# A change to a kernel

A Trainium2 kernel in raw Bass. Each change is traced through the code before it is run; then its result is given, and at the end why.

## The inputs

From the reference program:

~~~python
D_MODEL = 1024
BATCH = 1
SEQ = 512
DEPTH = 1
CTX_LEN = 256
GRID_W = 64
HG_HEADS = 8
HG_DK = 128
HG_DV = 128
HG_WK = HG_HEADS * HG_DK
HG_WV = HG_HEADS * HG_DV
HG_CHUNK = 32
RT_HEADS = 8
RT_DK = D_MODEL // RT_HEADS
RT_DV = 2 * D_MODEL // RT_HEADS
RT_WK = RT_HEADS * RT_DK
RT_WV = RT_HEADS * RT_DV
RT_CHUNK = 64
ROPE_BASE = 10000.0
D_FF = ((8 * D_MODEL // 3 + 255) // 256) * 256
EPS = 1e-6
GN_EPS = 1e-5
_SPLIT_SIZES = (HG_WK, HG_WK, HG_WK, HG_WV, HG_WV, RT_WK, RT_WK, RT_WV, RT_WV, D_MODEL, D_MODEL)
D_IN = sum(_SPLIT_SIZES)
_SPLIT_POINTS = tuple(int(v) for v in np.cumsum(_SPLIT_SIZES)[:-1])
kernel_name = "hybrid_hgrn2_retention_dit_block"
_drawn_inputs = setup_inputs
def setup_inputs(seed: int = 0) -> dict:
    key = jax.random.key(seed)
    ks = jax.random.split(key, 24)
    f32 = jnp.float32
    def nrm(k, shape, scale):
        return jax.random.normal(k, shape, f32) * scale
    gamma = 1.0 - 2.0 ** (-5.0 - jnp.arange(RT_HEADS, dtype=f32))
    theta0 = jnp.log(gamma) - jnp.log1p(-gamma)
    return {
        "x": nrm(ks[0], (BATCH, SEQ, D_MODEL), 1.0),
        "c": nrm(ks[1], (BATCH, D_MODEL), 1.0),
        "ctx": nrm(ks[2], (BATCH, CTX_LEN, D_MODEL), 1.0),
        "c_ctx": nrm(ks[3], (D_MODEL,), 1.0),
        "w_mod": nrm(ks[4], (DEPTH, D_MODEL, 6 * D_MODEL), 0.5 * D_MODEL ** -0.5),
        "b_mod": nrm(ks[5], (DEPTH, 6 * D_MODEL), 0.02),
        "norm1_w": 1.0 + nrm(ks[6], (DEPTH, D_MODEL), 0.02),
        "norm2_w": 1.0 + nrm(ks[7], (DEPTH, D_MODEL), 0.02),
        "w_in": nrm(ks[8], (DEPTH, D_MODEL, D_IN), D_MODEL ** -0.5),
        "hg_lb_fwd": nrm(ks[9], (DEPTH + 1, HG_WK), 0.1),
        "hg_lb_bwd": nrm(ks[10], (DEPTH + 1, HG_WK), 0.1),
        "hg_norm_w": 1.0 + nrm(ks[11], (DEPTH, HG_WV), 0.02),
        "rt_theta_fwd": theta0 + nrm(ks[12], (DEPTH, RT_HEADS), 0.1),
        "rt_theta_bwd": theta0 + nrm(ks[13], (DEPTH, RT_HEADS), 0.1),
        "w_proj_hgrn": nrm(ks[14], (DEPTH, HG_WV, D_MODEL), HG_WV ** -0.5),
        "w_proj_ret": nrm(ks[15], (DEPTH, RT_WV, D_MODEL), RT_WV ** -0.5),
        "w_out": nrm(ks[16], (DEPTH, D_MODEL, D_MODEL), D_MODEL ** -0.5),
        "w_ffn_gate": nrm(ks[17], (DEPTH, D_MODEL, D_FF), D_MODEL ** -0.5),
        "w_ffn_up": nrm(ks[18], (DEPTH, D_MODEL, D_FF), D_MODEL ** -0.5),
        "w_ffn_down": nrm(ks[19], (DEPTH, D_FF, D_MODEL), D_FF ** -0.5),
        "final_norm_w": 1.0 + nrm(ks[20], (D_MODEL,), 0.02),
    }
def setup_inputs(seed=0):
    import zlib
    import numpy as np
    out = dict(_drawn_inputs(seed))
    spreads = {}
    factors = {'norm1_w': 8.0,
     'norm2_w': 8.0,
     'hg_lb_fwd': 8.0,
     'hg_lb_bwd': 8.0,
     'hg_norm_w': 8.0,
     'final_norm_w': 2.949}
    for name, (base, spread) in spreads.items():
        noise = np.random.default_rng([zlib.crc32(name.encode()), seed]).standard_normal(out[name].shape)
        drawn = base * np.exp(spread * noise) if base else spread * noise
        out[name] = __import__('jax').numpy.asarray(drawn.astype(out[name].dtype))
    for name, factor in factors.items():
        out[name] = (out[name] * factor).astype(out[name].dtype)
    return out
~~~

## The kernel

This version passes the check below. Parts that the changes do not touch are left out, as marked.

~~~python
from contextlib import ExitStack
import numpy as np
import concourse.bass as bass
from concourse import mybir
F32 = mybir.dt.float32
F32R = mybir.dt.float32r
F16 = mybir.dt.float16
U8 = mybir.dt.uint8
ACT = mybir.ActivationFunctionType
ALU = mybir.AluOpType
P = 128
D = 1024
KT = D // P
L = 512
LC = 256
NT, NC = L // P, LC // P
H = 8
DK = 128
GRID_W = 64
D_FF = 2816
FT = D_FF // P
EPS, GN_EPS = 1e-6, 1e-5
QSCALE = DK ** -0.5
COL = dict(hq=0, hf_f=1024, hf_b=2048, hi=3072, hg=4096, rq=5120, rk=6144, rv=7168, rg=9216, ga=11264, gb=12288)
PC, PCC, PN1, PN2, PFN, PHG, PLF, PLB, PBM = 0, 8, 16, 24, 32, 40, 48, 64, 80
LBF, OMF, LBB, OMB, HGN, LGF, LGB, WC = 0, 1, 2, 3, 4, 5, 6, 7
HPN = 11
SLABS = {
    "rg0": (COL["rg"], 256, 0, False), "rg1": (COL["rg"], 256, 1, False), "g": (COL["hg"], 128, 0, False),
    "f": (COL["hf_f"], 128, 0, True), "b": (COL["hf_b"], 128, 0, True), "q": (COL["hq"], 128, 0, False),
    "v": (COL["hi"], 128, 0, True), "rk": (COL["rk"], 128, 0, True), "rv0": (COL["rv"], 256, 0, True),
    "rv1": (COL["rv"], 256, 1, True), "rq": (COL["rq"], 128, 0, False),
}
PROJ = {"pa": range(8), "pb0": range(4), "pb1": range(4, 8)}
NSLAB = len(SLABS) + len(PROJ)
HALVES = [64, 32, 16, 8, 4, 2, 1]
MOD_AFTER = {"q": 0, "rk": 1, "rg0": 2, "rq": 3}
STEPS = [
    "hstat'", "f.a", "rmean'", "f.b", "rcent'", "hnorm'", "f.d", "f.c", "f.e", "rvar'",
    "b.a", "b.b", "rnorm'", "b.d", "b.c", "b.e", "hp", "q.a", "q.b", "q.d", "pa'", "gates",
    "strip", "v.a", "v.b", "v.d", "mod0", "v.c", "v.e", "prep0", "pb0'", "Tv",
    "rk.a", "prep1", "mul0", "rk.b", "rk.d", "rk.c", "rk.e", "job0", "prep2", "mul1",
    "pb1'", "job1", "KVc", "prep3", "mul2", "post1", "rv0.a", "mod1", "job2", "prep4", "mul3", "post2", "rv0.b", "rv0.d", "rv0.c", "rv0.e",
    "job3", "prep5", "mul4", "post3", "Trv0", "rg0.a", "job4", "prep6", "mul5", "post4", "rg0.b", "rg0.d", "rv1.a",
    "job5", "prep7", "mul6", "post5", "rv1.b", "rv1.d", "mod2", "rv1.c", "rv1.e", "job6", "mul7",
    "rq.a", "job7", "mul8", "post6", "prep9", "post7", "rq.b", "rq.d", "Trv1", "rg1.a", "job8", "prep10", "mul9", "post8",
    "rg1.b", "rg1.d", "job9", "rkT", "mul10", "mod3", "g.a", "job10", "KVf", "rKV", "prep11", "g.b", "g.d", "KVb", "mul11",
    "att0", "att1", "av0", "att2", "av1", "att3", "av2", "hgo", "av3", "rstate",
]
PHASES = {
    "first": [s for s in STEPS if s[-1] != "'"],
    "loop": STEPS,
    "last": [s for s in STEPS if s[-1] == "'"],
}
def bank_uses():
    def uses(step):
        name, _, part = step.rstrip("'").partition(".")
        if part == "a":
            return [(name, "gemm")]
        if part == "c":
            return [(name + ".ctx", 2)]
        if name[:3] == "mod":
            return [(name + ".ctx", 2)]
        if name in PROJ:
            return [(f"{name[:2]}{n}", "gemm") for n in PROJ[name]]
        if name in ("Tv", "Trv0", "Trv1"):
            return [(name, "mix"), (name + "c", 2)]
        if name[:3] in ("job", "KVc", "KVf", "KVb", "rkT", "rKV", "att") or name in ("hstat", "rmean", "rvar"):
            return [(name, "mix")]
        return {"hgo": [("ho", 5)], "rstate": [("ro0", 6), ("ro1", 7)]}.get(name, [])
    bank, late, n_of = {}, set(), {"gemm": 0, "mix": 0}
    for step in STEPS:
        for name, kind in uses(step):
            if kind in n_of:
# ... lines 75 to 78 left out
            if step[-1] == "'":
                late.add(name)
    per = {b: sum(x == b for x in bank.values()) for b in range(8)}
    place = {}
    for phase, steps in PHASES.items():
        n = {b: 0 if phase == "first" else -sum(bank[x] == b for x in late) for b in range(8)}
        place[phase] = {"ho": 0, "ro0": 0, "ro1": 0}
        for step in steps:
            for name, _ in uses(step):
                place[phase][name] = n[bank[name]] + (per[bank[name]] if name in late else 0)
                n[bank[name]] += 1
    return bank, place, per
def slab_order():
    order = {}
    for phase, steps in PHASES.items():
        n = 0 if phase == "first" else -len(PROJ)
        order[phase] = {}
        for step in steps:
            name, _, part = step.rstrip("'").partition(".")
            if part == "a" or name in PROJ:
                order[phase][name] = n
                n += 1
    return order
def constants():
# ... lines 103 to 107 left out
    masks.append(np.eye(P, dtype=bool))
# ... lines 109 to 116 left out
    return {
        "k_ident": np.eye(P, dtype=np.float32),
        "k_masks": np.stack(masks, axis=1).reshape(P, 8 * P).astype(np.float32),
        "k_first": np.tile((pos % P != 0).astype(np.float32), (P, 1)),
# ... lines 121 to 124 left out
        "k_tpos": np.tile((pos + 1).astype(np.float16), (P, 1)),
        "k_spos": np.concatenate([LC - 1 - s, s], axis=1).astype(np.float32),
    }
def build(nc, a, out):
    bank_of, places, per = bank_uses()
    slabs = slab_order()
    with ExitStack() as top:
        def sem(name):
            return top.enter_context(nc.semaphore(name))
        begun = []
        def sem_from_1(name):
            begun.append(sem(name))
            return begun[-1]
        def after(eng, s, n):
            eng.wait_ge(s, n + 1)
        def sb(stack, name, shape, dt=F32):
            return stack.enter_context(nc.sbuf_tensor(name, shape, dt))
        psum = [top.enter_context(nc.psum_tensor(f"bank{i}", [P, 512], F32)) for i in range(8)]
        def bank(i):
            return psum[i][:, :]
        def at(name):
            return bank(bank_of[name])[:, 0:LC if name.endswith(".ctx") else L]
# ... lines 147 to 149 left out
        heads = sb(top, "heads", [P, H, HPN])
        modt = sb(top, "modt", [P, 48, 2])
        eps = sb(top, "eps", [P, 2])
# ... lines 153 to 166 left out
        def kp(tile, n=P):
            return tile[:, :].rearrange("p (k n) -> p k n", n=n)
        def load_slab(sp, slot, src, n, s):
            if s is not None:
                sp.wait_ge(lo_done, s + 1)
            sp.dma_start(kp(raw[slot], n), src).then_inc(w_landed[slot], 16)
        def split_hi(act, half, slot):
            act.wait_ge(w_landed[slot], half * 16 + 16)
            act.activation(whi[slot][:, :], raw[slot][:, :], ACT.Copy).then_inc(hi_done, 1)
        def split_lo(pool, s, slot):
            pool.wait_ge(hi_done, s + 1)
            pool.tensor_tensor(wlo[slot][:, :], raw[slot][:, :], whi[slot][:, :].bitcast(F32),
                               ALU.subtract).then_inc(lo_done, 1)
        def passes(pe, dst, slot, col, pair, pick, start, stop):
            cols = slice(col, col + P)
            pe.matmul(dst, whi[slot][:, cols], pick(pair[0]), start=start, stop=False)
            pe.matmul(dst, whi[slot][:, cols], pick(pair[1]), start=False, stop=False)
            return pe.matmul(dst, wlo[slot][:, cols], pick(pair[0]), start=False, stop=stop)
        full = [sem(f"full{i}") for i in range(8)]
        free = [sem_from_1(f"free{i}") for i in range(8)]
# ... lines 187 to 193 left out
        hsq_ready, hrs_ready, hy_done = sem("hsq_ready"), sem("hrs_ready"), sem("hy_done")
# ... lines 195 to 203 left out
        with ExitStack() as main:
            hc = [sb(main, n, [P, KT, LC], F32R) for n in ("hc_hi", "hc_lo")]
            masks = sb(main, "masks", [P, 8 * P], U8)
            first = sb(main, "first", [P, L])
# ... lines 208 to 212 left out
            with ExitStack() as st:
# ... lines 214 to 226 left out
                MOD_BANK = (1, 6, 7, 0)
# ... lines 228 to 237 left out
                with nc.Block() as block:
                    @block.sync
                    def _(sp):
                        def row(lo, n, src):
                            sp.dma_start(rows[lo:lo + n, :], src).then_inc(rows_in, 16)
# ... lines 243 to 266 left out
                            col, _, tile, _ = SLABS[list(slabs["first"])[slot]]
# ... lines 268 to 270 left out
                    def _(pool):
                        pool.memset(acc[0][:, :, :], 0.0).then_inc(slots_ready, 1)
                        pool.memset(acc[1][:, :, :], 0.0).then_inc(lo_done, 1)
                        pool.memset(ones[:, :], 1.0).then_inc(lo_done, 1)
                        for s in begun:
                            pool.nop().then_inc(s, 1)
                        for slot in range(2):
                            split_lo(pool, slot, slot)
                        for k in range(KT):
                            pool.wait_ge(hx_hi_done, k + 1)
                            pool.tensor_tensor(hx[1][:, k, :], u[k % 2][:, 0:L], hx[0][:, k, :].bitcast(F32), ALU.subtract).then_inc(u_split_lo, 1)
# ... lines 282 to 341 left out
                    def _(dve):
# ... lines 343 to 368 left out
                        dve.tensor_tensor(tmp[3][:, 0:8], chan[:, PLF:PLF + 8], chan[:, PLF + 8:PLF + 16], ALU.subtract)
                        dve.tensor_tensor(tmp[3][:, 8:16], chan[:, PLB:PLB + 8], chan[:, PLB + 8:PLB + 16], ALU.subtract).then_inc(lbs, 1)
                        dve.wait_ge(rstd_ready, 1)
                        for t in range(NT + NC):
# ... lines 373 to 383 left out
                        for k in range(KT):
# ... lines 385 to 387 left out
                            dve.drain()
                            dve.tensor_tensor(hc[1][:, k, :], u[k % 2][:, L:L + LC], hc[0][:, k, :].bitcast(F32), ALU.subtract).then_inc(u_split, 1)
                        dve.wait_ge(const_in, 16 * 11)
                        dve.tensor_copy(masks[:, :], masks_f[:, :])
            with ExitStack() as st:
                mraw = sb(st, "mraw", [P, KT, P])
                hp = sb(st, "hp", [P, HPN])
                q, kf, kb, bf, bb = [sb(st, n, [P, L]) for n in ("q", "kf", "kb", "bf", "bb")]
                kfc, kbc, gfc, gbc = [sb(st, n, [P, LC]) for n in ("kfc", "kbc", "gfc", "gbc")]
                vT = sb(st, "vT", [P, L + LC])
                v = sb(st, "v", [P, NT + NC, P])
                E = [sb(st, f"E{i}", [P, 2 * L]) for i in range(2)]
                att = sb(st, "att", [P, L])
                kTc = sb(st, "kTc", [P, 4, P])
# ... lines 402 to 404 left out
                rq, rk = sb(st, "rq", [P, L]), sb(st, "rk", [P, L])
# ... lines 406 to 408 left out
                strip = sb(st, "strip", [P, 7 * P])
# ... lines 410 to 413 left out
                EXPS = {0: 0, 1: 1, 2: 2, 3: 3, 4: 4, 5: 5, 6: 6, 7: 7, 9: 8, 10: 9, 11: 10}
                ARGS = {0: 0, 1: 1, 2: 2, 3: 3, 4: 4, 5: 5, 6: 6, 7: 7, 9: 8, 10: 9}
                NJ = 12
                def of(h, k, n):
                    number, late, _ = h
                    return number * k + (n - k * late)
                def wait_full(eng, name, h):
                    eng.wait_ge(full[bank_of[name]], of(h, per[bank_of[name]], places[h[2]][name] + 1))
                def wait_free(pe, name, h, *copied):
                    need = {bank_of[name]: places[h[2]][name]}
                    for other in copied:
                        need[bank_of[other]] = max(need.get(bank_of[other], -99), places[h[2]][other] + 1)
                    for b, n in need.items():
                        after(pe, free[b], of(h, per[b], n))
                def wait_emptied(eng, name, h):
                    after(eng, free[bank_of[name]], of(h, per[bank_of[name]], places[h[2]][name] + 1))
                def over_heads(eng, work):
                    work(0, "first")
                    with eng.Fori(1, H) as h:
                        work(h, "loop")
                    work(H, "last")
                def head_of(i, phase, step):
                    return (i, int(step[-1] == "'"), phase)
                def halves(t, h):
                    return t.rearrange("p (b s h) -> p b s h", s=2, h=h)
                def chunks(t):
                    return t.rearrange("p (c t) -> p c t", t=P)
                with nc.Block() as block:
# ... lines 442 to 467 left out
                        def work(i, phase):
                            for name, n in slabs[phase].items():
                                if phase != "first" or n >= 2:
                                    split_lo(pool, i * NSLAB + n, n % 2)
                                if name in MOD_AFTER:
                                    pool.wait_ge(mraw_in, i * 64 + (16 * MOD_AFTER[name] + 16))
                                    pool.tensor_tensor(mraw[:, :, :], mraw[:, :, :], silu_c[:, 0:KT].unsqueeze(2).to_broadcast([P, KT, P]), ALU.mult)
                                    for k in (4, 2, 1):
                                        pool.drain()
                                        m = pool.tensor_tensor(mraw[:, 0:k, :], mraw[:, 0:k, :], mraw[:, k:2 * k, :], ALU.add)
                                    m.then_inc(mraw_summed, 1)
# ... lines 479 to 482 left out
                    def _(pe):
# ... lines 484 to 499 left out
                        def transposes(h, name, src, n, *copied):
                            wait_free(pe, name, h, *copied)
                            for t in range(n):
                                m = pe.transpose(at(name)[:, t * P:(t + 1) * P], src(t), ident[:, :])
                            m.then_inc(full[bank_of[name]], 1)
                        def project(h, i, name, ys):
                            s = slabs[h[2]][name]
                            pe.wait_ge(lo_done, i * NSLAB + (s + 3))
                            for j, n in enumerate(PROJ[name]):
                                dst = f"{name[:2]}{n}"
                                wait_free(pe, dst, h)
                                for k, yt in enumerate(ys):
                                    m = passes(pe, at(dst), s % 2, k * 512 + j * P, y, lambda t: t[:, yt, :], k == 0, k == len(ys) - 1)
                                m.then_inc(full[bank_of[dst]], 1)
                        def head(pass_n, phase):
                            for step in PHASES[phase]:
# ... lines 516 to 602 left out
                                elif name == "rmean":
                                    pe.wait_ge(rsum_ready, of(h, 2, 1))
                                    wait_free(pe, name, h)
                                    pe.matmul(at(name), ones[:, 0:P], att[:, :], start=True, stop=True).then_inc(full[bank_of[name]], 1)
                                elif name == "rvar":
                                    pe.wait_ge(rsum_ready, of(h, 2, 2))
                                    wait_free(pe, name, h)
                                    pe.matmul(at(name), ones[:, 0:P], rk[:, :], start=True, stop=True).then_inc(full[bank_of[name]], 1)
                                elif name == "pa":
                                    pe.wait_ge(hy_done, of(h, 1, 1))
                                    project(h, pass_n, "pa", [0])
                                elif name in ("pb0", "pb1"):
                                    pe.wait_ge(ry_done, of(h, 1, 1))
                                    project(h, pass_n, name, [1, 2])
                        over_heads(pe, head)
                    @block.scalar
                    def _(act):
                        def head(pass_n, phase):
                            for step in PHASES[phase]:
# ... lines 622 to 624 left out
                                if step in ("rg0.d", "rg1.d", "g.d"):
                                    i = ("rg0", "rg1", "g").index(name)
                                    wait_full(act, name, h)
                                    if phase != "first":
                                        act.wait_ge(hy_done if name == "g" else ry_done, of(h, 1, 0))
                                    act.activation(gate[i][:, :], at(name), ACT.Silu).then_inc(free[bank_of[name]], 1)
                                elif step in ("f.d", "b.d"):
                                    wait_full(act, name, h)
                                    act.activation((bf if name == "f" else bb)[:, :], at(name), ACT.Sigmoid)
                                    act.activation((kf if name == "f" else kb)[:, :], at(name), ACT.Sigmoid, scale=-1.0).then_inc(free[bank_of[name]], 1)
                                elif step in ("f.e", "b.e"):
                                    src = name + ".ctx"
                                    wait_full(act, src, h)
                                    act.activation((gfc if name == "f" else gbc)[:, :], at(src), ACT.Sigmoid)
                                    act.activation((kfc if name == "f" else kbc)[:, :], at(src), ACT.Sigmoid, scale=-1.0).then_inc(free[bank_of[src]], 1)
                                elif step == "gates":
                                    act.drain()
                                    act.wait_ge(hp_ready, of(h, 1, 1))
                                    for t, lb, om in ((gfc, LBF, OMF), (gbc, LBB, OMB), (bf, LBF, OMF), (bb, LBB, OMB)):
                                        m = act.activation(t[:, :], t[:, :], ACT.Ln, bias=hp[:, lb:lb + 1], scale=hp[:, om:om + 1])
                                    m.then_inc(ln_ready, 1)
                                elif step == "strip":
                                    act.wait_ge(strip_arg, of(h, 1, 1))
                                    act.activation(strip[:, :], strip[:, :], ACT.Exp).then_inc(strip_exp, 1)
                                elif step == "q.d":
                                    wait_full(act, name, h)
                                    if phase != "first":
                                        act.wait_ge(hy_done, of(h, 1, 0))
                                    act.activation(q[:, :], at(name), ACT.Copy, scale=QSCALE).then_inc(free[bank_of[name]], 1)
                                elif step in ("v.d", "rv0.d", "rv1.d"):
                                    wait_full(act, name, h)
                                    act.activation(vT[:, 0:L], at(name), ACT.Copy).then_inc(free[bank_of[name]], 1)
                                elif step in ("v.e", "rv0.e", "rv1.e"):
                                    wait_full(act, name + ".ctx", h)
                                    act.activation(vT[:, L:L + LC], at(name + ".ctx"), ACT.Copy).then_inc(free[bank_of[name + ".ctx"]], 1)
                                elif step == "rk.e":
                                    wait_full(act, "rk.ctx", h)
                                    act.activation(rkc[:, :], at("rk.ctx"), ACT.Copy).then_inc(free[bank_of["rk.ctx"]], 1)
                                elif step == "Tv":
                                    wait_full(act, "Tv", h)
                                    act.activation(v[:, 0:NT, :], chunks(at("Tv")), ACT.Copy).then_inc(free[bank_of["Tv"]], 1)
                                    wait_full(act, "Tvc", h)
                                    act.activation(v[:, NT:NT + NC, :], chunks(at("Tvc")[:, 0:LC]), ACT.Copy).then_inc(free[bank_of["Tvc"]], 1)
# ... lines 668 to 674 left out
                                elif name.startswith("prep"):
                                    j = int(name[4:])
                                    e = E[j % 2]
                                    if j in ARGS:
                                        act.wait_ge(args_ready, of(h, len(ARGS), ARGS[j] + 1))
                                    if j == 0:
                                        act.activation(e[:, 0:L], e[:, 0:L], ACT.Exp).then_inc(exp_done, 1)
                                    elif 1 <= j <= 7:
                                        act.activation(e[:, :], e[:, :], ACT.Exp).then_inc(exp_done, 1)
                                    elif j in (9, 10):
                                        act.activation(e[:, 0:L], (bf if j == 9 else bb)[:, :], ACT.Exp)
                                        act.activation(e[:, L:2 * L], e[:, L:2 * L], ACT.Exp).then_inc(exp_done, 1)
                                    elif j == 11:
                                        wait_full(act, "job9", h)
                                        act.activation(e[:, 0:L], tpos[:, :], ACT.Exp, scale=hp[:, LGF:LGF + 1])
                                        act.activation(e[:, L:2 * L], tpos[:, ::-1], ACT.Exp, scale=hp[:, LGB:LGB + 1]).then_inc(exp_done, 1)
                                elif step in ("job0", "job9", "job10"):
                                    wait_full(act, step, h)
# ... lines 693 to 704 left out
                                elif step == "hstat":
                                    wait_full(act, "ho", h)
                                    act.activation(E[0][:, 0:L], at("ho"), ACT.Square).then_inc(hsq_ready, 1)
                                elif step == "rmean":
                                    wait_full(act, "ro0", h)
                                    act.activation(ratt[0][:, :], at("ro0"), ACT.Copy).then_inc(free[6], 1)
                                    wait_full(act, "ro1", h)
                                    act.activation(ratt[1][:, :], at("ro1"), ACT.Copy).then_inc(free[7], 1)
                                elif step == "hnorm":
                                    wait_full(act, "hstat", h)
                                    act.activation(E[0][:, L:2 * L], at("hstat"), ACT.Ln, bias=eps[:, 0:1], scale=1.0 / P).then_inc(free[bank_of["hstat"]], 1)
                                    act.drain()
                                    act.activation(E[0][:, L:2 * L], E[0][:, L:2 * L], ACT.Exp, scale=-0.5).then_inc(hrs_ready, 1)
                                elif step == "rcent":
                                    wait_emptied(act, "rmean", h)
                                    act.activation(rk[:, :], ratt[0][:, :], ACT.Square)
                                    act.activation(rq[:, :], ratt[1][:, :], ACT.Square).then_inc(rsq_ready, 1)
                                elif step == "rnorm":
                                    wait_full(act, "rvar", h)
                                    act.activation(rq[:, :], at("rvar"), ACT.Ln, bias=eps[:, 1:2], scale=1.0 / (2 * P)).then_inc(free[bank_of["rvar"]], 1)
                                    act.drain()
                                    act.activation(rq[:, :], rq[:, :], ACT.Exp, scale=-0.5).then_inc(rrs_ready, 1)
                                last = None
                                if name in PROJ:
                                    last = f"{name[:2]}{PROJ[name][-1]}"
                                elif name in SLABS and part == ("e" if SLABS[name][3] else "d"):
                                    last = name + (".ctx" if part == "e" else "")
                                if last:
                                    s = slabs[phase][name] + 2
                                    wait_full(act, last, h)
                                    split_hi(act, pass_n * (NSLAB // 2) + s // 2, s % 2)
                        over_heads(act, head)
                    @block.vector
                    def _(dve):
                        def rope(h, name, dst, scale, ready):
                            wait_full(dve, name, h)
                            ps = at(name)
                            tmp = ratt[0]
                            dve.scalar_tensor_tensor(out=dst[:, :], in0=ps, scalar=scale, in1=cosT[:, :], op0=ALU.mult, op1=ALU.mult)
                            dve.scalar_tensor_tensor(out=tmp[64:P, :], in0=ps[0:64, :], scalar=scale, in1=sinT[0:64, :], op0=ALU.mult, op1=ALU.mult)
                            dve.scalar_tensor_tensor(out=tmp[0:64, :], in0=ps[64:P, :], scalar=scale, in1=sinT[64:P, :], op0=ALU.mult,
                                                     op1=ALU.mult).then_inc(free[bank_of[name]], 1)
                            dve.drain()
                            dve.tensor_tensor(dst[:, :], dst[:, :], tmp[:, :], ALU.add).then_inc(ready, 1)
                        def accumulate(h, name, tiles, dst):
                            for n in tiles:
                                wait_full(dve, f"{name}{n}", h)
                                dve.tensor_tensor(dst[:, n, :], dst[:, n, :], at(f"{name}{n}"), ALU.add).then_inc(free[bank_of[f"{name}{n}"]], 1)
                        def head(pass_n, phase):
                            for step in PHASES[phase]:
# ... lines 755 to 763 left out
                                elif step == "gates":
                                    dve.wait_ge(ln_ready, of(h, 1, 1))
                                    e = E[0]
                                    dve.memset(e[:, LC - 1:LC + 1], 0.0)
# ... lines 768 to 780 left out
                                elif name.startswith("prep"):
                                    j = int(name[4:])
                                    e = E[j % 2]
                                    if 1 <= j <= 7:
                                        if j >= 2:
                                            wait_full(dve, f"job{j - 2}", h)
                                        hh = HALVES[j - 1]
                                        nb = L // (2 * hh)
# ... lines 789 to 830 left out
                                elif name.startswith("post"):
# ... lines 832 to 835 left out
                                        dve.tensor_copy(att[:, :], at("job1")).then_inc(free[bank_of["job1"]], 1)
                                    else:
                                        mask = masks[:, (j - 1) * P:j * P].unsqueeze(1).to_broadcast([P, NT, P])
                                        dve.copy_predicated(chunks(att[:, :]), mask, chunks(at(f"job{j}"))).then_inc(free[bank_of[f"job{j}"]], 1)
                                elif step == "rk.d":
                                    rope(h, "rk", rk, 1.0, rk_ready)
# ... lines 842 to 858 left out
                                elif name.startswith("att"):
                                    i = int(name[3:])
                                    wait_full(dve, name, h)
                                    if i == 0:
                                        dve.wait_ge(strip_exp, of(h, 1, 1))
                                        dve.tensor_tensor(strip[:, 3 * P:4 * P], strip[:, 3 * P:4 * P], ident[:, :], ALU.add)
                                        dve.drain()
                                    if i >= 2:
                                        dve.wait_ge(rav_done, of(h, 4, i - 1))
                                    o = (3 - i) * P
                                    dve.tensor_tensor(ratt[i % 2][:, :], at(name), strip[:, o:o + L], ALU.mult).then_inc(free[bank_of[name]], 1)
                                elif step == "rmean":
                                    wait_emptied(dve, "ro0", h)
                                    wait_emptied(dve, "ro1", h)
                                    dve.tensor_tensor(att[:, :], ratt[0][:, :], ratt[1][:, :], ALU.add).then_inc(rsum_ready, 1)
                                elif step == "rvar":
                                    dve.wait_ge(rsq_ready, of(h, 1, 1))
                                    dve.tensor_tensor(rk[:, :], rk[:, :], rq[:, :], ALU.add).then_inc(rsum_ready, 1)
                                elif step == "rcent":
                                    wait_full(dve, "rmean", h)
                                    for e in range(2):
                                        m = dve.scalar_tensor_tensor(out=ratt[e][:, :], in0=at("rmean"), scalar=-1.0 / (2 * P), in1=ratt[e][:, :],
                                                                     op0=ALU.mult, op1=ALU.add)
                                    m.then_inc(free[bank_of["rmean"]], 1)
                                elif step == "hnorm":
                                    dve.wait_ge(hrs_ready, of(h, 1, 1))
                                    dve.tensor_tensor(q[:, :], at("ho"), E[0][:, L:2 * L], ALU.mult).then_inc(free[5], 1)
                                    dve.drain()
                                    dve.scalar_tensor_tensor(out=q[:, :], in0=q[:, :], scalar=hp[:, HGN:HGN + 1], in1=gate[2][:, :],
                                                             op0=ALU.mult, op1=ALU.mult)
                                    dve.drain()
                                    dve.tensor_copy(y[0][:, 0, :], q[:, :])
                                    dve.drain()
                                    dve.tensor_tensor(y[1][:, 0, :], q[:, :], y[0][:, 0, :].bitcast(F32), ALU.subtract).then_inc(hy_done, 1)
                                elif step == "rnorm":
                                    dve.wait_ge(rrs_ready, of(h, 1, 1))
                                    for e in range(2):
                                        dve.tensor_tensor(ratt[e][:, :], ratt[e][:, :], rq[:, :], ALU.mult)
                                    dve.drain()
                                    for e in range(2):
                                        dve.tensor_tensor(ratt[e][:, :], ratt[e][:, :], gate[e][:, :], ALU.mult)
# ... lines 900 to 902 left out
                                    dve.drain()
                                    for e in range(2):
                                        m = dve.tensor_tensor(y[1][:, 1 + e, :], ratt[e][:, :], y[0][:, 1 + e, :].bitcast(F32), ALU.subtract)
                                    m.then_inc(ry_done, 1)
                                elif name in PROJ:
                                    accumulate(h, name[:2], PROJ[name], acc[0] if name == "pa" else acc[1])
                                elif step == "hp":
                                    dve.tensor_copy(hp[:, :], heads[:, bass.ds(pass_n, 1), :].rearrange("p a n -> p (a n)")).then_inc(hp_ready, 1)
                        over_heads(dve, head)
        tail = top
        full, free = tail_full, tail_free
        x1 = sb(tail, "x1", [P, KT, L])
        sqsum, sq, sc2 = sb(tail, "sqsum", [P, L]), sb(tail, "sq", [P, L]), sb(tail, "sc2", [P, KT])
# ... lines 916 to 923 left out
        SW = S0 + 2 * KT
        SF = SW + KT
        SD = SF + 2 * FT
        BEFORE_DOWN = [4 + FT // 2] * 4 + [6, 6, 3, 2]
        def product(pe, b, n_before, s, slot, pair, made=None):
            pe.wait_ge(lo_done, s + 3)
            after(pe, free[b], n_before)
            for k in range(KT):
                if made is not None:
                    pe.wait_ge(made, k + 1)
                m = passes(pe, bank(b), slot, k * P, pair, lambda t: t[:, k, :], k == 0, k == KT - 1)
            m.then_inc(full[b], 1)
        def one(t, n):
            return t[:, bass.ds(n, 1), :].rearrange("p a n -> p (a n)")
# ... lines 938 to 943 left out
                def gate_slab(i, j):
                    col = (COL["ga"] if j < 2 else COL["gb"]) + (j % 2) * P
                    cols = slice(col, col + P) if isinstance(i, int) else bass.ds(i * (2 * P) + col, P)
                    load_slab(sp, j % 2, w_in[:, :, cols], P, i * 4 + (S0 + j))
# ... lines 948 to 968 left out
            def _(pool):
                with pool.Fori(0, (SD + FT - S0 - 2) // 2) as i:
                    for slot in range(2):
                        split_lo(pool, i * 2 + (S0 + 2 + slot), slot)
# ... lines 973 to 997 left out
                def down(k, slot, first_, last):
                    pe.wait_ge(lo_done, k + (SD + 3))
                    after(pe, g_done, k + 1)
                    for n in range(KT):
                        if first_:
                            after(pe, free[n], BEFORE_DOWN[n])
                        m = passes(pe, bank(n), slot, n * P, g, lambda t: t[:, k, :] if isinstance(k, int) else one(t, k), first_, last)
                        if last:
                            m.then_inc(full[n], 1)
                    if not last:
                        m.then_inc(down_used, 1)
# ... lines 1009 to 1046 left out
                def rstd(b, n):
                    act.wait_ge(full[b], n)
                    act.activation(sqsum[:, :], bank(b), ACT.Ln, bias=eps[:, 0:1], scale=1.0 / D).then_inc(free[b], 1)
                    act.drain()
                    act.activation(sqsum[:, :], sqsum[:, :], ACT.Exp, scale=-0.5).then_inc(tail_rstd, 1)
# ... lines 1052 to 1110 left out
                def split_hx(k):
                    dve.wait_ge(nu_ready, k + 1)
                    dve.scalar_tensor_tensor(out=hx[1][:, k, :], in0=nn[k % 4][:, :], scalar=modt[:, 24 + k, 0:1], in1=hx[0][:, k, :].bitcast(F32),
                                             op0=ALU.add, op1=ALU.subtract).then_inc(hx2_ready, 1)
# ... lines 1115 to 1152 left out
_INS = ["x", "c", "ctx", "c_ctx", "w_mod", "b_mod", "norm1_w", "norm2_w", "w_in", "hg_lb_fwd", "hg_lb_bwd", "hg_norm_w",
        "rt_theta_fwd", "rt_theta_bwd", "w_proj_hgrn", "w_proj_ret", "w_out", "w_ffn_gate", "w_ffn_up", "w_ffn_down", "final_norm_w"]
def kernel(**inputs):
# ... lines 1156 to 1163 left out
    for name, arr in host.items():
        arrays[f"in_{name}_dram"] = arr
        aps[name] = nc.dram_tensor(f"in_{name}_dram", arr.shape, _mybir.dt.from_np(arr.dtype), kind="ExternalInput").ap()
    out = nc.dram_tensor("out_0_dram", (1, L, D), F32, kind="ExternalOutput").ap()
# ... lines 1168 to 1171 left out
~~~

## The check

Each version is built for the chip and then run in the instruction-level simulator with its race detector on. The run must end, and the outputs must be finite and agree with the reference within bounds. A version can fail by a data race, a semaphore race, a deadlock, NaN or inf, wrong values, a read of memory that it has not written, or a refusal by the build. The simulator fills memory that was never written with NaN and refuses most reads of bytes that still belong to an earlier tile.

## Change 1, to the kernel above

~~~diff
--- before.py
+++ after.py
@@ -34,18 +34,18 @@
 PROJ = {"pa": range(8), "pb0": range(4), "pb1": range(4, 8)}
 NSLAB = len(SLABS) + len(PROJ)
 HALVES = [64, 32, 16, 8, 4, 2, 1]
-MOD_AFTER = {"q": 0, "rk": 1, "rg0": 2, "rq": 3}
+MOD_AFTER = {"q": 0, "rg0": 1, "rq": 2, "g": 3}
 STEPS = [
-    "hstat'", "f.a", "rmean'", "f.b", "rcent'", "hnorm'", "f.d", "f.c", "f.e", "rvar'",
-    "b.a", "b.b", "rnorm'", "b.d", "b.c", "b.e", "hp", "q.a", "q.b", "q.d", "pa'", "gates",
-    "strip", "v.a", "v.b", "v.d", "mod0", "v.c", "v.e", "prep0", "pb0'", "Tv",
-    "rk.a", "prep1", "mul0", "rk.b", "rk.d", "rk.c", "rk.e", "job0", "prep2", "mul1",
-    "pb1'", "job1", "KVc", "prep3", "mul2", "post1", "rv0.a", "mod1", "job2", "prep4", "mul3", "post2", "rv0.b", "rv0.d", "rv0.c", "rv0.e",
-    "job3", "prep5", "mul4", "post3", "Trv0", "rg0.a", "job4", "prep6", "mul5", "post4", "rg0.b", "rg0.d", "rv1.a",
-    "job5", "prep7", "mul6", "post5", "rv1.b", "rv1.d", "mod2", "rv1.c", "rv1.e", "job6", "mul7",
-    "rq.a", "job7", "mul8", "post6", "prep9", "post7", "rq.b", "rq.d", "Trv1", "rg1.a", "job8", "prep10", "mul9", "post8",
-    "rg1.b", "rg1.d", "job9", "rkT", "mul10", "mod3", "g.a", "job10", "KVf", "rKV", "prep11", "g.b", "g.d", "KVb", "mul11",
-    "att0", "att1", "av0", "att2", "av1", "att3", "av2", "hgo", "av3", "rstate",
+    "f.a", "hstat'", "rmean'", "f.b", "rcent'", "f.d", "f.c", "f.e", "rvar'",
+    "b.a", "b.b", "b.d", "b.c", "b.e", "hgn'", "hp", "lns'", "gates", "norms'",
+    "q.a", "q.b", "q.d", "v.a", "v.b", "v.d", "v.c", "v.e", "prep0", "Tv",
+    "rk.a", "prep1", "mul0", "mod0", "rk.b", "rk.d", "rk.c", "rk.e", "job0", "prep2", "mul1", "pa'", "job1", "KVc",
+    "prep3", "mul2", "post1", "pb0'", "strip", "job2", "prep4", "mul3", "post2", "rv0.a", "rv0.b", "rv0.d", "rv0.c", "rv0.e",
+    "job3", "prep5", "mul4", "post3", "pb1'", "Trv0", "job4", "prep6", "mul5", "post4", "rg0.a", "rg0.b", "rg0.d", "mod1",
+    "job5", "prep7", "mul6", "post5", "rv1.a", "rv1.b", "rv1.d", "rv1.c", "rv1.e", "job6", "mul7",
+    "rq.a", "job7", "mul8", "post6", "prep9", "post7", "rq.b", "rq.d", "mod2", "Trv1", "rg1.a", "job8", "prep10", "mul9", "post8",
+    "rg1.b", "rg1.d", "job9", "prep11", "rkT", "mul10", "mul11", "g.a", "job10", "KVf", "rKV", "g.b", "g.d",
+    "att0", "KVb", "att1", "av0", "att2", "av1", "att3", "av2", "hgo", "av3", "mod3", "rstate",
 ]
 PHASES = {
     "first": [s for s in STEPS if s[-1] != "'"],
@@ -65,7 +65,9 @@
             return [(f"{name[:2]}{n}", "gemm") for n in PROJ[name]]
         if name in ("Tv", "Trv0", "Trv1"):
             return [(name, "mix"), (name + "c", 2)]
-        if name[:3] in ("job", "KVc", "KVf", "KVb", "rkT", "rKV", "att") or name in ("hstat", "rmean", "rvar"):
+        if name == "hstat":
+            return [(name, 7)]
+        if name[:3] in ("job", "KVc", "KVf", "KVb", "rkT", "rKV", "att") or name in ("rmean", "rvar"):
             return [(name, "mix")]
         return {"hgo": [("ho", 5)], "rstate": [("ro0", 6), ("ro1", 7)]}.get(name, [])
     bank, late, n_of = {}, set(), {"gemm": 0, "mix": 0}
@@ -82,7 +84,7 @@
     place = {}
     for phase, steps in PHASES.items():
         n = {b: 0 if phase == "first" else -sum(bank[x] == b for x in late) for b in range(8)}
-        place[phase] = {"ho": 0, "ro0": 0, "ro1": 0}
+        place[phase] = {x: place["loop"][x] for x in ("ho", "ro0", "ro1")} if phase == "last" else {}
         for step in steps:
             for name, _ in uses(step):
                 place[phase][name] = n[bank[name]] + (per[bank[name]] if name in late else 0)
@@ -392,6 +394,7 @@
             with ExitStack() as st:
                 mraw = sb(st, "mraw", [P, KT, P])
                 hp = sb(st, "hp", [P, HPN])
+                hgn = sb(st, "hgn", [P, 1])
                 q, kf, kb, bf, bb = [sb(st, n, [P, L]) for n in ("q", "kf", "kb", "bf", "bb")]
                 kfc, kbc, gfc, gbc = [sb(st, n, [P, LC]) for n in ("kfc", "kbc", "gfc", "gbc")]
                 vT = sb(st, "vT", [P, L + LC])
@@ -648,8 +651,6 @@
                                     act.activation(strip[:, :], strip[:, :], ACT.Exp).then_inc(strip_exp, 1)
                                 elif step == "q.d":
                                     wait_full(act, name, h)
-                                    if phase != "first":
-                                        act.wait_ge(hy_done, of(h, 1, 0))
                                     act.activation(q[:, :], at(name), ACT.Copy, scale=QSCALE).then_inc(free[bank_of[name]], 1)
                                 elif step in ("v.d", "rv0.d", "rv1.d"):
                                     wait_full(act, name, h)
@@ -710,19 +711,18 @@
                                     act.activation(ratt[0][:, :], at("ro0"), ACT.Copy).then_inc(free[6], 1)
                                     wait_full(act, "ro1", h)
                                     act.activation(ratt[1][:, :], at("ro1"), ACT.Copy).then_inc(free[7], 1)
-                                elif step == "hnorm":
+                                elif step == "lns":
                                     wait_full(act, "hstat", h)
                                     act.activation(E[0][:, L:2 * L], at("hstat"), ACT.Ln, bias=eps[:, 0:1], scale=1.0 / P).then_inc(free[bank_of["hstat"]], 1)
-                                    act.drain()
-                                    act.activation(E[0][:, L:2 * L], E[0][:, L:2 * L], ACT.Exp, scale=-0.5).then_inc(hrs_ready, 1)
+                                    wait_full(act, "rvar", h)
+                                    act.activation(rq[:, :], at("rvar"), ACT.Ln, bias=eps[:, 1:2], scale=1.0 / (2 * P)).then_inc(free[bank_of["rvar"]], 1)
                                 elif step == "rcent":
                                     wait_emptied(act, "rmean", h)
                                     act.activation(rk[:, :], ratt[0][:, :], ACT.Square)
                                     act.activation(rq[:, :], ratt[1][:, :], ACT.Square).then_inc(rsq_ready, 1)
-                                elif step == "rnorm":
-                                    wait_full(act, "rvar", h)
-                                    act.activation(rq[:, :], at("rvar"), ACT.Ln, bias=eps[:, 1:2], scale=1.0 / (2 * P)).then_inc(free[bank_of["rvar"]], 1)
+                                elif step == "norms":
                                     act.drain()
+                                    act.activation(E[0][:, L:2 * L], E[0][:, L:2 * L], ACT.Exp, scale=-0.5).then_inc(hrs_ready, 1)
                                     act.activation(rq[:, :], rq[:, :], ACT.Exp, scale=-0.5).then_inc(rrs_ready, 1)
                                 last = None
                                 if name in PROJ:
@@ -880,17 +880,16 @@
                                         m = dve.scalar_tensor_tensor(out=ratt[e][:, :], in0=at("rmean"), scalar=-1.0 / (2 * P), in1=ratt[e][:, :],
                                                                      op0=ALU.mult, op1=ALU.add)
                                     m.then_inc(free[bank_of["rmean"]], 1)
-                                elif step == "hnorm":
+                                elif step == "norms":
+                                    hn = E[0][:, L:2 * L]
                                     dve.wait_ge(hrs_ready, of(h, 1, 1))
-                                    dve.tensor_tensor(q[:, :], at("ho"), E[0][:, L:2 * L], ALU.mult).then_inc(free[5], 1)
+                                    dve.tensor_tensor(hn, at("ho"), hn, ALU.mult).then_inc(free[5], 1)
                                     dve.drain()
-                                    dve.scalar_tensor_tensor(out=q[:, :], in0=q[:, :], scalar=hp[:, HGN:HGN + 1], in1=gate[2][:, :],
-                                                             op0=ALU.mult, op1=ALU.mult)
+                                    dve.scalar_tensor_tensor(out=hn, in0=hn, scalar=hgn[:, 0:1], in1=gate[2][:, :], op0=ALU.mult, op1=ALU.mult)
                                     dve.drain()
-                                    dve.tensor_copy(y[0][:, 0, :], q[:, :])
+                                    dve.tensor_copy(y[0][:, 0, :], hn)
                                     dve.drain()
-                                    dve.tensor_tensor(y[1][:, 0, :], q[:, :], y[0][:, 0, :].bitcast(F32), ALU.subtract).then_inc(hy_done, 1)
-                                elif step == "rnorm":
+                                    dve.tensor_tensor(y[1][:, 0, :], hn, y[0][:, 0, :].bitcast(F32), ALU.subtract).then_inc(hy_done, 1)
                                     dve.wait_ge(rrs_ready, of(h, 1, 1))
                                     for e in range(2):
                                         dve.tensor_tensor(ratt[e][:, :], ratt[e][:, :], rq[:, :], ALU.mult)
@@ -906,6 +905,8 @@
                                     m.then_inc(ry_done, 1)
                                 elif name in PROJ:
                                     accumulate(h, name[:2], PROJ[name], acc[0] if name == "pa" else acc[1])
+                                elif step == "hgn":
+                                    dve.tensor_copy(hgn[:, :], heads[:, bass.ds(pass_n + (-1), 1), HGN:HGN + 1].rearrange("p a n -> p (a n)"))
                                 elif step == "hp":
                                     dve.tensor_copy(hp[:, :], heads[:, bass.ds(pass_n, 1), :].rearrange("p a n -> p (a n)")).then_inc(hp_ready, 1)
                         over_heads(dve, head)
~~~

### Trace

**1. Hunks in order.**
- `MOD_AFTER`: the four modulation sums now follow slabs q, rg0, rq, g.
- `STEPS`: new order; `hnorm`/`rnorm` become `lns`/`norms`, and `hgn` is new. Slab order, bank rotation and engine order are all derived from it.
- `bank_uses`: `hstat` is pinned to PSUM bank 7 and leaves the mix rotation.
- `place`: `ho`, `ro0`, `ro1` start empty; "last" inherits the loop's values.
- `hgn`: new [P,1] SBUF tile.
- `q.d`: its `hy_done` wait is removed.
- ACT: `lns` does both Ln, `norms` does both Exp.
- DVE: `norms` works in `E[0][:, L:2*L]` instead of `q`, with `hgn` as scalar. `hgn` is copied from `heads` row `pass_n - 1`.

**2. Slab numbers.** First phase: f0 b1 q2 v3 rk4 rv0 5 rg0 6 rv1 7 rq8 rg1 9 g10, so 11 slabs. In the loop n starts at -3, and pass 1 begins at 14-3=11: f11 b12 q13 v14 rk15 pa16 pb0 17 rv0 18 pb1 19 rg0 20 rv1 21 rq22 rg1 23 g24. Pass 2 begins at 25. Pass 7 ends at 108, and the last phase has pa109, pb0 110, pb1 111. The sequence has no gap, and slots follow parity because 14 is even. ACT's `split_hi` points come in the order f.e, b.e, q.d, v.e, rk.e, pa, pb0, rv0.e, pb1, rg0.d, rv1.e, rq.d, rg1.d, g.d, the same order, so the `hi_done` counts match. `project` waits for `i*NSLAB + s + 3`, the slab count plus the two memset increments.

**3. Can the modulation sums deadlock?** Pool meets q, rg0, rq, g and waits for `mraw_in` of i*64+16, 32, 48, 64. Reloading `mraw` must follow PE's previous mod. mod0 stands after rk.a and before rg0; mod1 after rg0.d and before rv1.a; mod2 after rq.d, needing slabs only through rq; mod3 near the end, needing the sum made after g. At the next head's q, Pool has already split f, b and q, while PE's mod3 needs none of them. No cycle follows from the printed lines. SP's reload lines are left out.

**4. Bank 7 counts.** If bank 7 holds only `ro1` and `hstat` (the rotation lists are left out), `per[7]` = 2. First: `ro1` place 0. Loop: n starts at -1, `hstat` = -1+2 = 1, `ro1` = 0. Pass 1: `hstat` is absolute 1*2+1-2 = 1, and `ro1` is 2. Last: `hstat` is 16+1-2 = 15, and the inherited `ro1` place 0 gives 14. PE `hstat` in pass 1 waits for one release of bank 7. That is ACT's `ratt[1]` copy in `rmean`, which waits only for `ro1` and follows ACT's own `hstat` Square, which waits only for `ho`. ACT does not wait for PE's `hstat` until `lns`. PE then goes on to `rmean`, whose DVE sum needs the same two copies. No cycle, and no write lands on an unread `ro1`.

**5. Bank 5 is held longer, until `norms`.** Does a use before `norms` land there? With hstat removed, `rmean` and `rvar` take the rotation slots of the old `hstat` and `rmean`. Neither old slot could be bank 5: releasing `ho` depended on both old steps finishing, so the original would have stuck. f.a keeps its gemm place and preceded the same dependency. b.a also keeps its place, but the printed lines do not name its bank. That remains a small open point.

**6. Cross-engine waits around `lns`/`norms`.** ACT `lns` needs PE `rvar`, which needs DVE's second `rsum_ready`, which needs ACT `rcent`; all precede `lns`. DVE `gates` needs ACT `gates`, which needs DVE `hp`, and that comes earlier. DVE `norms` needs ACT `norms`, whose Exp operations follow a drain. For pass i, `of(h, 1, 1)` is i, the number of increments then made. The chain is acyclic.

**7. `E[0]` between `lns` and `norms`.** DVE `gates` clears columns 255 and 256 of `E[0]`, and prep0 takes the Exp of columns 0 to 511. `lns` and `norms` use 512 to 1023, so those accesses are disjoint. DVE's lines 768 to 780 are left out. PE `hstat` presumably reads the squares in 0 to 511 (its lines are left out); DVE `gates` waits for `ln_ready`, set after ACT passed `wait_full(act, "hstat", h)`, so that read is over. prep2's DVE arguments rewrite `E[0]` after `norms` on the same in-order queue. The in-place chain has `dve.drain()` between dependent operations, and its first operation takes only one PSUM input.

**8. `hgn` and `hp`.** In pass 1 `hgn` reads row 0, and in the last row 7: the head being finished. It is written before its read, with the drain after the first `norms` operation in between. The Trainium skill's page on VectorE warns that a same-engine read after write may be stale; here the drain and other operations intervene. Now `hp` is overwritten before `norms`: can ACT's prep11 still be reading it? DVE `rvar` waits for `rsq_ready`, raised by ACT `rcent` of this pass, and the PSUM page gives ScalarE's queue as strict FIFO. The previous prep11 has finished.

**9. Removed wait at `q.d`.** `norms` no longer touches `q`. Previous-head readers on DVE are behind DVE's `rcent`, and ACT passed `wait_emptied(act, "rmean", h)` before `q.d`. PE's `hgo` precedes the `ho` that ACT also awaited. The removed wait is covered.

**10. Other moved reads.** `gate[2]` is rewritten at g.d only after `hy_done`. `rk` and `rq` are rewritten by rope after `norms` on DVE, and PE's read of `rk` ended before `rrs_ready`. `vT` still goes Tv, rv0, Trv0, rv1, Trv1. prep11 moves ahead of job10, but `wait_full(act, "job9", h)` protects `E[1]` from mul9's reads. `exp_done` order stays 9, 10, 11. mul11 now precedes job10, KVf, rKV and KVb; its destination is left out. KVb moves behind att0 but still precedes hgo. `strip` moves before job2 and its consumer att0 still waits for `strip_exp`; its argument lines are left out.

**11. Weighing.** No fault is established. The riskiest new access is the normalisation inside `E[0][:, L:2*L]` with `gates` running between, closed by the column split at 512 and by `hrs_ready`; the early `hp` overwrite is closed by `rsq_ready`. What remains is the unseen destination of mul11, the strip arguments and b.a's bank, of which a data race or a deadlock would be the likeliest result. The forecast is a pass.

Verdict before the run: it passes the check (chance of passing: 77 in 100).

### Result

The version failed with a data race.

~~~text
RaceCondition: Single-core race (core 0)
WRITE(ratt0) without proper synchronization with prior op READ(ratt0) which is DVE instruction #187, but this WRITE is only synchronized with DVE instructions through #186.
Prior Instruction I-3061 : DVE TensorTensor out=[dt.float32r@y_lo_set+512:[[1536, 128], [1, 512]]] in=[dt.float32@ratt0_set:[[512, 128], [1, 512]], dt.float32@y_hi_set+512:[[1536, 128], [1, 512]]] op=AluOpType.subtract 
Current Instruction I-3093 : DVE TensorScalarPtr out=[dt.float32@ratt0_set+32768:[[512, 64], [1, 512]]] in=[dt.float32@bank0_set:[[512, 64], [1, 512]], 1, dt.float32@sinT_set:[[512, 64], [1, 512]]] op0=AluOpType.mult reverse0=False op1=AluOpType.mult reverse1=False apply_transpose=False is_tensor_scalar_addr=False is_scalar_tensor_tensor=True is_tensor_tensor_scan=False negate_second_output=False 
~~~

## Trying a fix

The current instruction I-3093 is rope's first write to `tmp[64:P, :]` for `rk.d`, with `tmp = ratt[0]`. It is ordered only after DVE instructions through #186. The prior read, I-3061, is DVE #187: the `e = 0` subtract into `y[1][:, 1 + e, :]` at the end of `norms`, behind its last drain. Before the change, `rnorm` preceded `hp`; DVE `gates` waited for `ln_ready`, which ACT raises after `hp_ready`, itself raised by a DVE copy behind that subtract. Change 1's `STEPS` order puts `norms'` after `gates`, so that round trip no longer covers its reads. A repair must retire them before rope overwrites `ratt0`. A drain after `ry_done` covers both subtracts for every later DVE step; the other reads in `norms` already have a drain behind them.

~~~diff
--- before.py
+++ after.py
@@ -904,4 +904,5 @@
                                         m = dve.tensor_tensor(y[1][:, 1 + e, :], ratt[e][:, :], y[0][:, 1 + e, :].bitcast(F32), ALU.subtract)
                                     m.then_inc(ry_done, 1)
+                                    dve.drain()
                                 elif name in PROJ:
                                     accumulate(h, name[:2], PROJ[name], acc[0] if name == "pa" else acc[1])
~~~

The drain completes both final subtracts before DVE reaches `rk.d`, so rope's write follows the read of `ratt0`. It changes no semaphore count, bank place or allocation, and the subtracts wait for nothing later, so it adds no deadlock. The remaining risk is another fault in the reordered loop that this race hid, chiefly the left-out writes of `mul11` and the strip arguments. The first head has already run past its version of those steps. Chance of passing: 84 in 100.

The patched version passed the check.

The run confirms that the message's race is gone and no other appeared; the patched version was not run on a chip. The one-line drain after `ry_done` cures the fault with real DVE order and keeps the whole change. Just ahead of `rope`'s first write to `tmp` would be another place.

## Why change 1 failed

The rule is read from the message and the repair: a DVE write counts as ordered only behind DVE instructions that a drain or semaphore chain covers. The old order had a second round trip besides the one through `gates`: `pb0'` stood before `rk.d`, and its `accumulate` waits for PE, which waits for `ry_done`. The change moves that step behind `rk.d` too, and `rope`'s own `wait_full` on rk does not depend on `ry_done`.

The added `dve.drain()` after `ry_done` supplies real ordering before that write. On a chip, harm is unlikely (not run): the skill calls VectorE strict FIFO, and the e = 1 subtract and rope's first `scalar_tensor_tensor` lie between. Its stale-data measurements concern reads after writes, removed by one intervening operation, so the objection is likely the checker's alone.

The trace in hindsight. Step 10 was incomplete at "`rk` and `rq` are rewritten by rope after `norms` on DVE". That sentence is true of those two tiles, but it let queue order close same-engine reuse and listed rope's `dst` tiles without `tmp = ratt[0]`. No step visited that tile's new rewrite. Comparing `STEPS` would have shown it: after `norms'`, no printed DVE wait before `rk.d` depends on `ry_done`, whereas previously `gates` and `pb0'` both stood in that interval.

Step 6 checked `gates` only for a cycle and missed that moving it before `norms'` removes its ordering of `norms`' last reads. Step 7 used the same weak reason, "on the same in-order queue", for prep2's rewrite of `E[0]`; its conclusion holds because `norms` runs further `dve.drain()` calls after its last read of `hn`, which cover that read. Step 11 therefore ranked the wrong access as riskiest. The slab and bank-7 counts recount correctly. Step 5's open point about b.a's bank led to no failure in the patched version.

To carry over. When a schedule is reordered, list every scratch tile last read by a DVE step that moved or that has lost a wait or drain behind it, `ratt[0]` in `norms` included, and find the drain or semaphore round trip before its next DVE write; for this race detector, queue order alone does not close it.
